# A change to a kernel

A Trainium2 kernel in raw Bass. Each change is traced through the code before it is run; then its result is given, and at the end why.

## The inputs

From the reference program:

~~~python
D_MODEL = 2048
BATCH = 1
SEQ = 256
DEPTH = 1
GMLP_CHUNK = 128
GMLP_GROUPS = 4
GMLP_GROUP_DIM = 128
GMLP_WIDTH = GMLP_GROUPS * GMLP_GROUP_DIM
DN_HEADS = 8
DN_HEAD_DIM = 128
DN_WIDTH = DN_HEADS * DN_HEAD_DIM
DN_CONV = 4
DN_CHUNK = 64
XA_HEADS = 4
XA_HEAD_DIM = 128
XA_WIDTH = XA_HEADS * XA_HEAD_DIM
N_MEM = 256
MIX_WIDTH = GMLP_WIDTH + DN_WIDTH + XA_WIDTH
EPS = 1e-6
SEG_WIDTHS = (GMLP_WIDTH, GMLP_WIDTH, GMLP_WIDTH,
              DN_WIDTH, DN_WIDTH, DN_WIDTH, DN_WIDTH, DN_HEADS, DN_HEADS,
              XA_WIDTH, XA_WIDTH)
IN_WIDTH = sum(SEG_WIDTHS)
SPLIT_POINTS = tuple(sum(SEG_WIDTHS[:i + 1]) for i in range(len(SEG_WIDTHS) - 1))
CHUNK = 64
Q_BLOCK = 2 * CHUNK
HEAD_DIM = 128
SB_HEADS = 8
FOX_HEADS = 8
SB_WIDTH = SB_HEADS * HEAD_DIM
FOX_WIDTH = FOX_HEADS * HEAD_DIM
IN_SPLITS = [SB_WIDTH, SB_WIDTH, SB_WIDTH,
             FOX_WIDTH, FOX_WIDTH, FOX_WIDTH,
             FOX_HEADS,
             D_MODEL, D_MODEL]
PEER_HEADS = 8
def setup_inputs(seed=0):
    out = dict(first_inputs(seed))
    for name, value in second_inputs(seed + 1).items():
        if name != "x":
            out[name + "_2"] = value
    return out
def setup_inputs(seed=0):
    import zlib
    import numpy as np
    out = dict(_drawn_inputs(seed))
    spreads = {}
    factors = {'mem_norm_g': 4.917,
     'norm_mix_gain_2': 2.681,
     'norm_final_gain_2': 7.358,
     'norm_ffn_gain_2': 4.768}
    for name, (base, spread) in spreads.items():
        noise = np.random.default_rng([zlib.crc32(name.encode()), seed]).standard_normal(out[name].shape)
        drawn = base * np.exp(spread * noise) if base else spread * noise
        out[name] = __import__('jax').numpy.asarray(drawn.astype(out[name].dtype))
    for name, factor in factors.items():
        out[name] = (out[name] * factor).astype(out[name].dtype)
    return out
~~~

## The kernel

This version passes the check below. Parts that the changes do not touch are left out, as marked.

~~~python
import concourse.bass as bass
from concourse import mybir
from concourse.alu_op_type import AluOpType as ALU
from contextlib import ExitStack
F32 = mybir.dt.float32
F32R = mybir.dt.float32r
U32 = mybir.dt.uint32
ACT = mybir.ActivationFunctionType
AX = mybir.AxisListType.X
P = 128
D = 2048
KT = D // P
S = 256
TT = S // P
EPS = 1e-6
SCALE = float(P) ** -0.5
NEG_INF = -1e30
DN_HEADS = 8
HEADS = 8
XA_HEADS = 4
GROUPS = 4
CHUNK = 64
CHUNKS = S // CHUNK
LEVELS = 6
TAPS = 4
TOPK = 16
RING = 4
HALF = KT // 2
ONEHOTS = 16
GATE_GROUPS = (1, 1, 2) * 4
KV_UNITS, IN_UNITS, OUT_UNITS, IN2_UNITS, BR_UNITS = 8, 52, KT, 80, KT // 2 * 2
EXPERT_CHUNKS = 8
CHUNK_UNITS = 2 * KT
U_KV = 0
U_IN = U_KV + KV_UNITS
U_OUT = U_IN + IN_UNITS
U_IN2 = U_OUT + OUT_UNITS
U_BR = U_IN2 + IN2_UNITS
U_OUT2 = U_BR + BR_UNITS
U_Q = U_OUT2 + OUT_UNITS
U_EXP = U_Q + OUT_UNITS
U_END = U_EXP + EXPERT_CHUNKS * CHUNK_UNITS
AHEAD = 3
IDENT, ONES, TRI_LE, TRI_LT, TRI_GT, C64_LE, C64_GT, IOTA, LEVEL0 = range(9)
NCONST = LEVEL0 + LEVELS
G_MEM, G_LN, G_FINAL, G_MIX, G_FFN, G_OUT = range(6)
def shape_constants():
    import numpy as np
    a, b = np.arange(P)[:, None], np.arange(P)[None, :]
    same = (a // CHUNK) == (b // CHUNK)
    rows = [a == b, a >= 0 * b, a <= b, a < b, a > b, same & (a <= b), same & (a > b), 0 * a + b]
    for lev in range(LEVELS):
        s = 1 << lev
        rows.append((a // (2 * s) == b // (2 * s)) & (a // s < b // s))
    return np.ascontiguousarray(np.stack([(r + 0 * b).astype(np.float32) for r in rows], 1))
def expert_order():
    order = [("up", e) for e in range(AHEAD)] + [("down", 0)]
    for e in range(AHEAD, EXPERT_CHUNKS):
        order += [("up", e), ("down", e - AHEAD + 1)]
    return order + [("down", e) for e in range(EXPERT_CHUNKS - AHEAD + 1, EXPERT_CHUNKS)]
ORDER = expert_order()
def first_unit(kind, e):
    return U_EXP + KT * ORDER.index((kind, e))
class Chain:
    def __init__(self, eng, sem):
        self.eng, self.sem, self.n, self.steps = eng, sem, 0, 0
    def __call__(self, ins):
        ins.then_inc(self.sem, 1)
        self.n = self.n + 1
        self.steps += 1
        self.eng.wait_ge(self.sem, self.n)
    def loop(self, start, end, per, body):
        base, s0 = self.n, self.steps
        with self.eng.Fori(start, end) as i:
            self.n = i * per + (base - start * per)
            body(i)
        assert self.steps - s0 == per, (self.steps - s0, per)
        self.n = base + (end - start) * per
def program(nc, ap, out, g_dram):
    ctx = ExitStack()
    with ctx:
        base = [16512]
        def at(name, shape, off, dt=F32):
            return nc.alloc_sbuf_tensor_at(name, shape, dt, offset=off)
        def take(nbytes):
            off = base[0]
            base[0] += (nbytes + 31) // 32 * 32
            assert base[0] <= 229344, base[0]
            return off
        def sem(name):
            return ctx.enter_context(nc.semaphore(name))
        K = 1024
# ... lines 93 to 95 left out
        X = at("X", [P, KT, S], take(16 * K))
# ... lines 97 to 109 left out
        A = lambda k: o_A + int(k * K)
        def c(n):
            return cst[:, n, :]
        ab_bias, a_log, f_bias, eps = small[:, 16:32], small[:, 32:40], small[:, 40:48], small[:, 9:10]
        ident = c(IDENT)
        ones = c(ONES)
        mixed = at("mixed", [P, KT, S], A(0))
        qkv = at("qkv", [P, 24, S], A(16))
# ... lines 118 to 132 left out
        wst = at("wst", [P, GROUPS, P], o_T + 10 * K)
        bs_row = at("bs_row", [1, GROUPS * P], o_T + 12 * K)
        kbg = at("kbg", [P, 16, P], o_hi)
        kd = at("kd", [P, 16, P], o_hi + 8 * K)
        at_ = at("at_", [P, 16, P], o_lo)
        ait = at("ait", [P, 16, P], o_lo + 8 * K)
        pt = at("pt", [P, 16, P], o_T)
        qt = at("qt", [P, 16, P], o_T + 8 * K)
        dec = at("dec", [P, 16, P], A(40))
        xt = at("xt", [P, 16, P], A(48))
        expr = at("expr", [P, 8, S], A(48))
        st = [at("st0", [P, 8, P], A(48)), at("st1", [P, 8, P], A(56))]
        vn = at("vn", [P, 8, P], A(52))
        odn = at("odn", [P, 8, S], o_lo)
        odn_sq = at("odn_sq", [P, 8, S], o_T)
        odn_rs = at("odn_rs", [P, 8, S], A(40))
        vb = at("vb", [P, 16, P], A(32))
        kcd = at("kcd", [P, 16, P], A(24))
        sm = A(64.5)
        nx = at("nx", [P, 16], sm)
        rs = at("rs", [P, 16], sm + 64)
        gbt = at("gbt", [P, TT, 2, 8], sm + 128)
        gcol = at("gcol", [P, TT, 2, 8], sm + 256)
        ecol = at("ecol", [P, TT, 2, 8], sm + 384)
        bex = at("bex", [P, TT, 8], sm + 512)
        gc8 = at("gc8", [8, S], sm + 640)
# ... lines 159 to 164 left out
        qk_rs = at("qk_rs", [P, 8, S], o_T + 8 * K)
# ... lines 166 to 207 left out
        banks = ctx.enter_context(nc.psum_tensor("banks", [P, 8, 512], F32))
        unit_ps = banks[:, 0:2, :]
        ps = banks[:, 2:8, :]
        psf = ps.rearrange("p b n -> p (b n)")
        ps_a = banks[:, 4:8, :].rearrange("p b n -> p (b n)")
        ps_b = banks[:, 0:4, :].rearrange("p b n -> p (b n)")
# ... lines 214 to 220 left out
        conv_y, conv_used = sem("conv_y"), sem("conv_used")
        signals = {}
        def sg(name):
            if name not in signals:
                signals[name] = sem(name)
            return signals[name]
        def gated(e):
            up = hid_upper if e < EXPERT_CHUNKS - 2 else (xhi, xlo)[e % 2]
            return up, hid_lower[e % 3]
        GH = HEADS // 2
        SCORES = GH * 3 * P
# ... lines 232 to 234 left out
        def pq(g):
            two = banks[:, 6:8, :] if g % 2 == 0 else banks[:, 0:2, :]
            return two[:, 0, :], two[:, 1, :]
        block = ctx.enter_context(nc.Block())
        @block.sync
        def _(sp):
            sp.dma_start(mem_in[:], ap["mem"]).then_inc(mem_ld, 16)
            sp.dma_start(cst[:], ap["consts"]).then_inc(cst_in, 16)
            sp.dma_start(gains[:], ap["gains"]).then_inc(cst_in, 16)
            sp.dma_start(cw[:], ap["conv"]).then_inc(cst_in, 16)
            sp.dma_start(wab[:], ap["w_abf"]).then_inc(cst_in, 16)
            sp.dma_start(small[:, 0:1], ap["dn_g"]).then_inc(cst_in, 16)
            sp.dma_start(small[:, 1:9], ap["gmlp_ln"]).then_inc(cst_in, 16)
            sp.dma_start(small[:, 16:48], ap["head_rows"]).then_inc(cst_in, 16)
            sp.dma_start(X[:], ap["x"]).then_inc(x_ld, 16)
            def load(src, u0, i, j):
                lead = i * 8 + (2 * (u0 + j) - 6)
                if not (isinstance(lead, int) and lead <= 0):
                    sp.wait_ge(lo_ready, lead)
                n = i * RING + j
                sp.dma_start(raw[:, j, :, :].rearrange("p k m -> p (k m)"),
                             src[bass.ds(n, 1)].rearrange("a p n -> p (a n)")).then_inc(raw_in[j], 16)
            def stream(src, n, u0, first=0):
                with sp.Fori(first, n // RING) as i:
                    for j in range(RING):
                        load(src, u0, i, j)
            for i in range(KV_UNITS // RING):
                for j in range(RING):
                    load(ap["w_kv"], U_KV, i, j)
            stream(ap["w_in"], 24, U_IN)
            sp.wait_ge(sg("xa_out"), 1)
            sp.dma_start(wst[:], ap["ws"]).then_inc(ws_ld, 16)
            sp.dma_start(bs_row[:], ap["bs"]).then_inc(ws_ld, 16)
            stream(ap["w_in"], IN_UNITS, U_IN, 24 // RING)
            for j in range(RING):
                load(ap["w_out"], U_OUT, 0, j)
            stream(ap["w_out"], OUT_UNITS, U_OUT, 1)
            stream(ap["w_in2"], IN2_UNITS, U_IN2)
            stream(ap["w_br"], BR_UNITS, U_BR)
            stream(ap["w_out2"], OUT_UNITS, U_OUT2)
            sp.wait_ge(lin_lo2, 2 * 6)
            sp.dma_start(skt[:], ap["sub_keys"]).then_inc(sk_ld, 16)
            stream(ap["w_q"], OUT_UNITS, U_Q)
            stream(ap["w_exp"], EXPERT_CHUNKS * CHUNK_UNITS, U_EXP)
        @block.gpsimd
        def _(pool):
            def lower(n):
                with pool.Fori(0, n) as i:
                    for j in range(RING):
                        for h in range(2):
                            s = (2 * j + h) % 4
                            pool.wait_ge(hi_ready, i * 8 + (2 * j + h + 1))
                            pool.tensor_tensor(wlo[:, s, :, :], raw[:, j, h * HALF:(h + 1) * HALF, :],
                                               whi[:, s, :, :].bitcast(F32), ALU.subtract).then_inc(lo_ready, 1)
            lower(U_END // RING)
        @block.scalar
        def _(act):
            step = Chain(act, a_chain)
            def conv_unit(i, u0, d):
                j = d % RING
                act.wait_ge(raw_in[j], i * 16 + 16 * ((u0 + d) // RING + 1))
                for h in range(2):
                    lead = i * 8 + (2 * (u0 + d) + h - 3)
                    if not (isinstance(i, int) and lead <= 0):
                        act.wait_ge(pe_half, lead)
                    act.activation(whi[:, (2 * j + h) % 4, :, :], raw[:, j, h * HALF:(h + 1) * HALF, :],
                                   ACT.Copy).then_inc(hi_ready, 1)
            def segment(u0, n, body=None, first=False, after=None):
                def run(i):
                    for j in range(RING):
                        if u0 + j + 1 < U_END or not isinstance(i, int):
                            conv_unit(i, u0, j + 1)
                        if body:
                            body(i, j, u0)
                        if after and j in after:
                            after[j]()
                if after:
                    assert n == RING
                    return run(0)
                if first:
                    run(0)
                with act.Fori(1 if first else 0, n // RING) as i:
                    run(i)
            def into(dst, func):
                def body(i, j, u0):
                    act.wait_ge(pe_half, i * 8 + (2 * (u0 + j) + 2))
                    act.activation(dst[:, bass.ds(i * RING + j, 1), :], unit_ps[:, j % 2:j % 2 + 1, 0:S], func
                                   ).then_inc(evac[j % 2], 1)
                return body
            def wait_units(u):
                act.wait_ge(evac[0], u // 2)
                act.wait_ge(evac[1], u // 2)
            def norm_squares(n, src):
                for q in range(4):
                    act.activation(T16[:, 4 * q:4 * q + 4, :], src[:, 4 * q:4 * q + 4, :], ACT.Square).then_inc(norm_sq, 1)
            def residual_segment(n, u0):
                segment(u0, 8)
                for q in range(4):
                    act.wait_ge(evac[0], (u0 + 4 * q + 4) // 2)
                    act.wait_ge(evac[1], (u0 + 4 * q + 4) // 2)
                    act.activation(T16[:, 4 * q:4 * q + 4, :], X[:, 4 * q:4 * q + 4, :], ACT.Square).then_inc(norm_sq, 1)
                    if q < 1 or (q < 2 and u0 + KT < U_END):
                        segment(u0 + 8 + 4 * q, 4)
                    elif q == 1:
                        segment(u0 + 12, 4, after={3: lambda: None})
            def rsqrt_of(dst, sums, n):
                step(act.activation(dst, sums, ACT.Ln, scale=1.0 / n, bias=eps))
                return act.activation(dst, dst, ACT.Exp, scale=-0.5)
            def norm_root(n):
                act.wait_ge(norm_sum, n + 1)
                if n == 0:
                    act.wait_ge(sg("eps_set"), 1)
                rsqrt_of(rstd[:], psf[:, 0:S], D).then_inc(norm_std, 1)
            def upper(ready, src=T16):
                for q in range(4):
                    act.wait_ge(*ready[q])
                    act.activation(xhi[:, 4 * q:4 * q + 4, :], src[:, 4 * q:4 * q + 4, :], ACT.Copy).then_inc(lin_hi, 1)
            act.wait_ge(cst_in, 16 * 7)
            act.activation(wab_hi[:], wab[:], ACT.Copy).then_inc(sg("wab_hi"), 1)
            act.wait_ge(mem_ld, 16)
            norm_squares(0, mem_in)
# ... lines 356 to 373 left out
            act.activation(decay[:], a_log, ACT.Exp).then_inc(sg("softplus"), 1)
            act.activation(gbt[:, :, 1, :], gbt[:, :, 1, :], ACT.Sigmoid).then_inc(sg("beta"), 1)
            act.wait_ge(sg("xa_max"), 1)
            for n in range(8):
# ... lines 378 to 382 left out
            act.wait_ge(sg("ln_centred"), 1)
            act.activation(vsq[:], gv[:], ACT.Square).then_inc(sg("ln_sq"), 1)
            segment(U_IN + 24, 4, into(mixed[:, 8:12, :], ACT.Silu))
            act.wait_ge(sg("gcol_in"), 1)
            act.activation(ecol[:], gcol[:], ACT.Exp).then_inc(sg("ecol"), 1)
            def layer_std():
                act.wait_ge(sg("ln_sqsum"), 1)
                rsqrt_of(rstd[:], psf[:, 1536:1536 + S], GROUPS * P).then_inc(sg("ln_std"), 1)
            def head_squares(w):
                if w == 0:
                    act.wait_ge(sg("sgu"), 1)
                act.activation(qk_sq[:], qkv[:, 8 * w:8 * w + 8, :], ACT.Square).then_inc(sg("qk_sq"), 1)
            def head_norms(w):
                act.wait_ge(sg("qk_ss"), w + 1)
                if w:
                    act.wait_ge(sg("qk_scaled"), w)
                rsqrt_of(qk_rs[:].rearrange("p h n -> p (h n)"), ps_a, 1).then_inc(sg("qk_rs"), 1)
            def conv_quad(i, after={}):
                for j in range(RING):
                    conv_unit(i, U_IN + 28, j + 1)
                    if i or j:
                        act.wait_ge(conv_y, i * 4 + j)
                        act.activation(qkv[:, bass.ds(i * RING + (j - 1), 1), :], ycv[:, (j + 1) % 2:(j + 1) % 2 + 1, :], ACT.Silu
                                       ).then_inc(conv_used, 1)
                    if j in after:
                        after[j]()
            conv_quad(0, {1: layer_std})
            conv_quad(1)
            conv_quad(2)
            conv_quad(3, {1: lambda: head_squares(0)})
            conv_quad(4, {1: lambda: head_norms(0), 2: lambda: head_squares(1)})
            conv_quad(5, {2: lambda: head_norms(1)})
            act.wait_ge(conv_y, 24)
            act.activation(qkv[:, 23, :], ycv[:, 1, :], ACT.Silu).then_inc(conv_used, 1)
            act.wait_ge(sg("dec_arg"), 16)
            act.activation(expr[:].rearrange("p h n -> p (h n)"), ps_a, ACT.Exp).then_inc(sg("exp_row"), 1)
            act.activation(dec[:], dec[:], ACT.Exp).then_inc(sg("dec_exp"), 1)
            for g in range(4):
                act.wait_ge(sg("inv_p0"), g + 1)
                act.activation(pt[:, 4 * g:4 * g + 4, :].rearrange("p a n -> p (a n)"), ps[:, g, :], ACT.Copy
                               ).then_inc(sg("inv_upd"), 1)
            with act.Fori(1, LEVELS) as lev:
                for g in range(4):
                    act.wait_ge(sg("inv_x"), lev * 4 + (g - 3))
                    act.activation(xt[:, 4 * g:4 * g + 4, :].rearrange("p a n -> p (a n)"), ps[:, g, :], ACT.Copy
                                   ).then_inc(sg("inv_xc"), 1)
            act.wait_ge(sg("kcd_mm"), 1)
            act.activation(kcd[:].rearrange("p a n -> p (a n)"), psf[:, 0:2048], ACT.Copy, scale=-1.0).then_inc(sg("kcd"), 1)
            for cch in range(CHUNKS):
                cols = slice(cch * CHUNK, (cch + 1) * CHUNK)
                act.wait_ge(sg("o_out"), cch + 1)
                act.activation(odn_sq[:, :, cols], odn[:, :, cols], ACT.Square).then_inc(sg("odn_sq"), 1)
                act.wait_ge(sg("odn_ss"), cch + 1)
                rsqrt_of(odn_rs[:, :, cols], ps[:, 5, :].rearrange("p (h n) -> p h n", h=8), P).then_inc(sg("odn_rs"), 1)
            upper([(sg("mixed_done"), CHUNKS)] * 4, mixed)
            residual_segment(2, U_OUT)
            norm_root(2)
            act.wait_ge(sg("x2_done"), 1)
            norm_squares(3, X)
            norm_root(3)
            upper([(lin_src, 8 + q + 1) for q in range(4)])
            segment(U_IN2, 16, into(sga, ACT.Sigmoid))
            segment(U_IN2 + 16, 16, into(sgb, ACT.Sigmoid))
            act.wait_ge(sg("f_in"), 1)
# ... lines 447 to 458 left out
            for g in range(2):
                act.wait_ge(sg("fx_max"), g + 1)
                for n in range(2 * GH):
                    src = za_g[g][:, n * P:(n + 1) * P] if n < GH else za_g[g][:, GH * P + (n - GH) * S:GH * P + (n - GH + 1) * S]
                    col = slice(2 * GH * g + n, 2 * GH * g + n + 1)
                    act.activation(src, src, ACT.Exp, bias=nfx[:, col], accum_out=rfx[:, col]).then_inc(sg("fx_exp"), 1)
            for g in range(2):
                act.wait_ge(sg("fx_pt_mm"), g + 1)
                act.activation(zb_g[g], at_banks[g][:, 0:SCORES], ACT.Copy).then_inc(sg("fx_pt"), 1)
            upper([(sg("sb_done"), 1), (sg("sb_done"), 2), (sg("fx_done"), 1), (sg("fx_done"), 2)])
            segment(U_BR, BR_UNITS)
# ... lines 470 to 474 left out
            def gather(g16):
                b = g16 % 2
                if g16 >= 2:
                    act.wait_ge(sg(f"gate_store{b}"), g16 // 2 * 16)
                for q in range(4):
                    act.wait_ge(sg("gate_mm"), g16 * 16 + (4 * q + 4))
                    act.activation(gst[:, b, :, 4 * q:4 * q + 4].rearrange("p e t -> p t e"),
                                   ps[:, q, :].rearrange("p (t e) -> p t e", t=4), ACT.Copy).then_inc(sg("gate_out"), 1)
                act.wait_ge(sg("gate_out"), g16 * 4 + 4)
                act.dma_start(g_dram[g16],
                              gst[:, b, :, :].rearrange("p e t -> p (e t)")).then_inc(sg(f"gate_store{b}"), 16)
            def load_gates(e):
                if e:
                    act.wait_ge(sg("gates_used"), 4 * e)
                else:
                    for b in range(2):
                        act.wait_ge(sg(f"gate_store{b}"), 8 * 16)
                act.dma_start(gch[:], g_dram[:, :, e * (KT * 16):(e + 1) * (KT * 16)].rearrange("g p n -> p g n")
                              ).then_inc(sg("gate_in"), 16)
            def exp_gates():
                act.wait_ge(sg("gate_arg"), 1)
                g3 = picks[:, :, 2, :]
                act.activation(g3, g3, ACT.Exp).then_inc(sg("gate_exp"), 1)
# ... lines 498 to 538 left out
        def _(dve):
            step = Chain(dve, v_chain)
            def norm(n, src, gain, dst, low=None, done=None):
                dve.wait_ge(norm_std, n + 1)
                for k in range(KT):
                    ins = dve.scalar_tensor_tensor(dst[:, k, :], src[:, k, :], gains[:, gain, k:k + 1], rstd[:],
                                                   ALU.mult, ALU.mult)
                    if done is None and k % 4 == 3:
                        ins.then_inc(lin_src, 1)
                        if k == 11:
                            lower_half(low, 0)
                if done is not None:
                    ins.then_inc(done, 1)
                else:
                    lower_half(low, 1)
            def lower_half(n, half, src=T16):
                for q in (2 * half, 2 * half + 1):
                    dve.wait_ge(lin_hi, 4 * n + q + 1)
                    dve.tensor_tensor(xlo[:, 4 * q:4 * q + 4, :], src[:, 4 * q:4 * q + 4, :],
                                      xhi[:, 4 * q:4 * q + 4, :].bitcast(F32), ALU.subtract).then_inc((lin_lo, lin_lo2)[half], 1)
            def lower(n, src=T16):
                lower_half(n, 0, src)
                lower_half(n, 1, src)
            def segment(u0, n, body):
                with dve.Fori(0, n // RING) as i:
                    for j in range(RING):
                        dve.wait_ge(pe_half, i * 8 + (2 * (u0 + j) + 2))
                        body(i, j).then_inc(evac[j % 2], 1)
            def blk(t, i, j):
                return t[:, bass.ds(i * RING + j, 1), :]
            def into(dst, scale=None):
                def body(i, j):
                    src = unit_ps[:, j % 2:j % 2 + 1, 0:S]
                    if scale is None:
                        return dve.tensor_copy(blk(dst, i, j), src)
                    return dve.tensor_scalar(blk(dst, i, j), src, scale, None, ALU.mult)
                return body
            def add_to_x(i, j):
                return dve.tensor_tensor(blk(X, i, j), unit_ps[:, j % 2:j % 2 + 1, 0:S], blk(X, i, j), ALU.add)
# ... lines 578 to 607 left out
            step(dve.reciprocal(rs[:, 0:8], rs[:, 0:8]))
            dve.tensor_tensor(xa_p[:], xa_p[:], rs[:, 0:8].unsqueeze(2).broadcast_to([P, 8, S]), ALU.mult).then_inc(sg("xa_norm"), 1)
            dve.wait_ge(sg("xa_pt_mm"), 1)
            dve.tensor_copy(xa_pt[:].rearrange("p h a n -> p (h a n)"), psf[:, 1024:3072]).then_inc(sg("xa_pt"), 1)
            dve.wait_ge(sg("xa_out"), 1)
            dve.tensor_tensor(mixed[:, 12:16, :].rearrange("p h n -> p (h n)"), psf[:, 0:1024],
                              mixed[:, 12:16, :].rearrange("p h n -> p (h n)"), ALU.mult).then_inc(sg("xa_done"), 1)
            dve.wait_ge(sg("ln_sum"), 1)
            step(dve.tensor_scalar(mean[:], psf[:, 1024:1024 + S], 1.0 / (GROUPS * P), None, ALU.mult))
            dve.tensor_tensor(gv[:], gv[:], mean[:].unsqueeze(1).broadcast_to([P, GROUPS, S]), ALU.subtract).then_inc(sg("ln_centred"), 1)
            dve.wait_ge(ws_ld, 32)
            dve.tensor_tensor(wst[:], wst[:], c(TRI_LE).unsqueeze(1).broadcast_to([P, GROUPS, P]), ALU.mult).then_inc(sg("ws_masked"), 1)
            dve.wait_ge(sg("gsum_mm"), 1)
            step(dve.tensor_copy(gc8[:], psf[0:8, 512:512 + S]))
            step(dve.tensor_copy(bt8[:], psf[0:8, 256:512]))
            dve.tensor_copy(gcol[:].rearrange("p a b h -> p (a b h)"), psf[:, 768:800]).then_inc(sg("gcol_in"), 1)
            dve.wait_ge(sg("ecol"), 1)
            step(dve.tensor_tensor(bex[:], gbt[:, :, 1, :], ecol[:, :, 0, :], ALU.mult))
            dve.wait_ge(sg("stage_zero"), 1)
            def conv(i):
                for j in range(RING):
# ... lines 629 to 634 left out
                    if j >= 2 or i:
                        dve.wait_ge(conv_used, i * 4 + (j - 1))
                    step(dve.tensor_scalar(y, s[:, 0:S], w(0), None, ALU.mult))
                    for k in range(1, TAPS):
# ... lines 639 to 641 left out
                        else:
                            ins.then_inc(conv_y, 1)
            def scale_heads(w):
                t = qkv[:, 8 * w:8 * w + 8, :]
                dve.wait_ge(sg("qk_rs"), w + 1)
                dve.scalar_tensor_tensor(t, qk_rs[:], (SCALE, 1.0)[w], t, ALU.mult, ALU.mult).then_inc(sg("qk_scaled"), 1)
            conv(0)
            dve.wait_ge(sg("ln_std"), 1)
            step(dve.tensor_tensor(gv[:], gv[:], rstd[:].unsqueeze(1).broadcast_to([P, GROUPS, S]), ALU.mult))
            for g in range(GROUPS):
                ins = dve.tensor_scalar(gv[:, g, :], gv[:, g, :], small[:, 1 + g:2 + g], small[:, 5 + g:6 + g], ALU.mult, ALU.add)
            ins.then_inc(sg("ln_out"), 1)
            conv(1)
            dve.wait_ge(sg("v_t"), 1)
# ... lines 656 to 667 left out
            v4 = lambda t: t[:].rearrange("p (h a) n -> p h a n", a=2)
            pk = ps_b.rearrange("p (h a n) -> p h a n", h=8, a=2)
            dve.wait_ge(sg("row_bc"), 1)
            for h in range(8):
                for t in range(TT):
                    dve.tensor_scalar(dec[:, 2 * h + t, :], ps_a[:, h * S + t * P:h * S + (t + 1) * P],
                                      gcol[:, t, 0, h:h + 1], 0.0, ALU.subtract, ALU.min).then_inc(sg("dec_arg"), 1)
            dve.wait_ge(sg("k_t"), 1)
            for t in range(TT):
                step(dve.tensor_tensor(v4(kbg)[:, :, t, :], pk[:, :, t, :], bex[:, t, :].unsqueeze(2).broadcast_to([P, 8, P]), ALU.mult))
                ins = dve.tensor_tensor(v4(kd)[:, :, t, :], pk[:, :, t, :], ecol[:, t, 1, :].unsqueeze(2).broadcast_to([P, 8, P]), ALU.mult)
                if t == 0:
                    step(ins)
                else:
                    ins.then_inc(sg("k_tok"), 1)
            dve.wait_ge(sg("dec_exp"), 1)
            step(dve.tensor_tensor(dec[:], dec[:], c(C64_LE).unsqueeze(1).broadcast_to([P, 16, P]), ALU.mult))
            dve.wait_ge(sg("kk"), 1)
            dve.tensor_tensor(f3(at_), ps_a, f3(dec), ALU.mult).then_inc(sg("kk_out"), 1)
            dve.wait_ge(sg("v_dt"), 1)
            for t in range(TT):
                ins = dve.tensor_tensor(v4(vb)[:, :, t, :], pk[:, :, t, :], gbt[:, t, 1, :].unsqueeze(2).broadcast_to([P, 8, P]), ALU.mult)
                if t == 0:
                    step(ins)
                else:
                    ins.then_inc(sg("v_tok"), 1)
            dve.wait_ge(sg("qk"), 1)
            dve.tensor_tensor(f3(ait), ps_a, f3(dec), ALU.mult).then_inc(sg("qk_out"), 1)
            dve.wait_ge(sg("exp_row"), 1)
            step(dve.tensor_copy(egl[:], expr[:].rearrange("p h (c n) -> p h c n", n=CHUNK)[:, :, :, CHUNK - 1]))
            qf = qkv[:, 0:8, :].rearrange("p h n -> p (h n)")
            step(dve.tensor_tensor(qf, qf, expr[:].rearrange("p h n -> p (h n)"), ALU.mult))
            dve.wait_ge(sg("beta_bc"), 1)
            dve.wait_ge(sg("kk_out"), 1)
            four = lambda t, g: t[:, 4 * g:4 * g + 4, :]
            flat4 = lambda t, g: four(t, g).rearrange("p a n -> p (a n)")
            for g in range(4):
                step(dve.tensor_tensor(flat4(at_, g), ps_b[:, g * 512:(g + 1) * 512], flat4(at_, g), ALU.mult))
                step(dve.tensor_tensor(four(dec, g), four(at_, g), c(LEVEL0).unsqueeze(1).broadcast_to([P, 4, P]), ALU.mult))
                dve.tensor_tensor(four(qt, g), ident.unsqueeze(1).broadcast_to([P, 4, P]), four(dec, g), ALU.subtract).then_inc(sg("inv_q0"), 1)
            dve.wait_ge(sg("inv_q0"), 4)
            for g in range(4):
                dve.tensor_tensor(four(dec, g), four(at_, g), c(LEVEL0 + 1).unsqueeze(1).broadcast_to([P, 4, P]), ALU.mult).then_inc(sg("inv_a"), 1)
            def level(lev, last=False):
                if not last:
                    for g in range(4):
                        m = cst[:, bass.ds(lev + (LEVEL0 + 1), 1), :].broadcast_to([P, 4, P])
                        dve.wait_ge(sg("inv_x"), lev * 4 + (g - 3))
                        dve.tensor_tensor(four(dec, g), four(at_, g), m, ALU.mult).then_inc(sg("inv_a"), 1)
                for g in range(4):
                    dve.wait_ge(sg("inv_pq"), lev * 4 + (g - 3))
                    step(dve.tensor_tensor(flat4(pt, g), flat4(pt, g), pq(g)[0], ALU.subtract))
                    dve.tensor_tensor(flat4(qt, g), flat4(qt, g), pq(g)[1], ALU.subtract).then_inc(sg("inv_upd"), 1)
            step.loop(1, LEVELS - 1, 4, level)
            level(LEVELS - 1, last=True)
            def finish(cch):
                cols = slice(cch * CHUNK, (cch + 1) * CHUNK)
                o, gate = odn[:, :, cols], mixed[:, 4:12, cols]
                dve.wait_ge(sg("odn_rs"), cch + 1)
                step(dve.scalar_tensor_tensor(o, o, small[:, 0:1], odn_rs[:, :, cols], ALU.mult, ALU.mult))
                dve.tensor_tensor(gate, gate, o, ALU.mult).then_inc(sg("mixed_done"), 1)
            for cch in range(CHUNKS):
                po = CHUNK * (cch % 2)
# ... lines 731 to 733 left out
                if cch < CHUNKS - 1:
                    dve.wait_ge(sg("ds_mm"), cch + 1)
                    if cch == 0:
                        dve.tensor_copy(st[1][:].rearrange("p h n -> p (h n)"), psf[:, 1536:2560]).then_inc(sg("state"), 1)
                    else:
                        for h in range(8):
                            ins = dve.scalar_tensor_tensor(st[(cch + 1) % 2][:, h, :], st[cch % 2][:, h, :], egl[:, h, cch:cch + 1],
                                                           psf[:, 1536 + h * P:1536 + (h + 1) * P], ALU.mult, ALU.add)
                        ins.then_inc(sg("state"), 1)
                dve.wait_ge(sg("o_mm"), cch + 1)
                dve.tensor_copy(odn[:, :, cch * CHUNK:(cch + 1) * CHUNK], ps[:, 2, :].rearrange("p (h n) -> p h n", h=8)
                                ).then_inc(sg("o_out"), 1)
                if cch:
                    finish(cch - 1)
            finish(CHUNKS - 1)
            lower(2, mixed)
            segment(U_OUT, OUT_UNITS, add_to_x)
            norm(2, X, G_FINAL, X, done=sg("x2_done"))
            dve.wait_ge(sg("x2_done"), 1)
            norm(3, X, G_MIX, T16, 3)
            dve.wait_ge(lin_lo2, 8)
            dve.wait_ge(sg("f_mm"), 1)
            dve.tensor_copy(f8[:], psf[0:8, 0:S]).then_inc(sg("f_row"), 1)
            dve.wait_ge(sg("f_t"), 1)
            dve.tensor_tensor(fcol[:], psf[:, S:S + 16].rearrange("p (a n) -> p a n", a=TT),
                              f_bias.unsqueeze(1).broadcast_to([P, TT, 8]), ALU.add).then_inc(sg("f_in"), 1)
            dve.wait_ge(sg("f_ln"), 1)
            dve.scalar_tensor_tensor(fcol[:], fcol[:], 0.0, fl[:], ALU.min, ALU.subtract).then_inc(sg("f_col"), 1)
# ... lines 762 to 785 left out
            def keep_values(g, moved, kept):
                dve.wait_ge(moved, g + 1)
                dve.tensor_copy(values(g), at_banks[g][:, 0:GH * S]).then_inc(kept, 1)
# ... lines 789 to 807 left out
            for g in range(2):
# ... lines 809 to 812 left out
                step(dve.tensor_tensor(l0(fa), l0(fa), rfx[:, n:n + GH].unsqueeze(2).broadcast_to([P, GH, P]), ALU.mult))
                dve.tensor_tensor(l1(fa), l1(fa), rfx[:, n + GH:n + 2 * GH].unsqueeze(2).broadcast_to([P, GH, S]), ALU.mult).then_inc(sg("fx_p"), 1)
            for g in range(2):
                keep_values(g, sg("fx_vt_mm"), sg("fx_vt"))
# ... lines 817 to 835 left out
            def top16(vals, idx, src):
                work = rest[:, 0:src.shape[-1]]
                step(dve.max(vals[:, 0:8], src))
                step(dve.max_index(idx[:, 0:8], vals[:, 0:8], src))
                step(dve.match_replace(work, vals[:, 0:8], src, -3.0e38))
                step(dve.max(vals[:, 8:16], work))
                step(dve.max_index(idx[:, 8:16], vals[:, 8:16], work))
# ... lines 843 to 888 left out
            def onehots(g16):
                for b8 in range(0, ONEHOTS, 8):
                    if not isinstance(g16, int):
                        dve.wait_ge(sg("gate_mm"), g16 * ONEHOTS + (b8 + 8 - ONEHOTS))
                    row = sel[:, 1:2, bass.ds(g16 * ONEHOTS + b8, 8)].rearrange("p a n -> p (a n)")
                    dve.tensor_tensor(oh2[:, b8:b8 + 8, :], c(IOTA).unsqueeze(1).broadcast_to([P, 8, P]),
                                      row.unsqueeze(2).broadcast_to([P, 8, P]), ALU.is_equal).then_inc(sg("oh2"), 1)
                    for b in range(b8, b8 + 8):
                        col = lambda a: sel[:, a, bass.ds(g16 * ONEHOTS + b, 1)]
                        dve.tensor_scalar(oh1[:, b, :], c(IOTA), col(0), col(2), ALU.is_equal, ALU.mult).then_inc(sg("oh"), 1)
# ... lines 899 to 934 left out
        def _(pe):
            def mm(o, lhsT, rhs, start=True, stop=True, **k):
                return nc.tensor.matmul(o, lhsT, rhs, start=start, stop=stop, **k)
# ... lines 938 to 960 left out
            def segment(u0, n, paired=False, hi=xhi, lo=xlo, ready=None):
                first = int(ready is not None)
                for j in range(2 * first):
                    unit_body(u0, j, hi, lo, u0 // 2, paired, ready)
                with pe.Fori(first, n // 2) as i:
                    for j in range(2):
                        unit_body(i * 2 + u0, j, hi, lo, i + u0 // 2, paired)
            def norm_sums(n, quarters=range(4)):
                for q in quarters:
                    pe.wait_ge(norm_sq, 4 * n + q + 1)
                    for k in range(4 * q, 4 * q + 4):
                        z = mm(psf[:, 0:S], ones, T16[:, k, :], k == 0, k == KT - 1)
                if q == 3:
                    z.then_inc(norm_sum, 1)
            def residual_segment(n, u0, hi=xhi, lo=xlo, ready=None):
                segment(u0, 12, False, hi, lo, ready)
                norm_sums(n, (0, 1))
                segment(u0 + 12, 4, False, hi, lo)
                norm_sums(n, (2, 3))
            def tr(o, i, idn=None):
                return nc.tensor.transpose(o, i, ident if idn is None else idn)
# ... lines 982 to 991 left out
            def narrow(col, n, done):
                for k in range(KT):
                    mm(psf[0:n, 0:S], wab_hi[:, k, col:col + n], xhi[:, k, :], k == 0, False)
                    mm(psf[0:n, 0:S], wab_hi[:, k, col:col + n], xlo[:, k, :], False, False)
                    z = mm(psf[0:n, 0:S], wab_lo[:, k, col:col + n], xhi[:, k, :], False, k == KT - 1)
                z.then_inc(done, 1)
            def by_token(rows, n, done):
                for t in range(TT):
                    z = tr(psf[:, S + t * n:S + (t + 1) * n], rows[:, t * P:(t + 1) * P], ident[0:n, 0:n])
                z.then_inc(done, 1)
# ... lines 1002 to 1066 left out
            def head_sums(w):
                pe.wait_ge(sg("qk_sq"), w + 1)
                for h in range(8):
                    z = mm(ps_a[:, h * S:(h + 1) * S], ones, qk_sq[:, h, :])
                z.then_inc(sg("qk_ss"), 1)
            segment(U_IN + 40, 4)
            pe.wait_ge(sg("gmlp_out"), 1)
            head_sums(0)
            segment(U_IN + 44, 4)
            pe.wait_ge(sg("qk_rs"), 1)
            head_sums(1)
            segment(U_IN + 48, 4)
            pe.wait_ge(evac[0], U_OUT // 2)
            pe.wait_ge(evac[1], U_OUT // 2)
            pe.wait_ge(sg("qk_scaled"), 2)
            for n in range(16):
                z = tr(ps_b[:, n * P:(n + 1) * P], qkv[:, 8 + n // 2, (n % 2) * P:(n % 2 + 1) * P])
            z.then_inc(sg("k_t"), 1)
            def rows(dst, src, done):
                for h in range(8):
                    z = mm(dst[:, h * S:(h + 1) * S], ident[0:8, h:h + 1].to_broadcast([8, P]), src[:, :])
                z.then_inc(done, 1)
            pe.wait_ge(sg("gcol_in"), 1)
            rows(ps_a, gc8, sg("row_bc"))
            pe.wait_ge(sg("k_tok"), 1)
            pe.wait_ge(conv_used, 24)
            for n in range(16):
                z = tr(ps_b[:, n * P:(n + 1) * P], qkv[:, 16 + n // 2, (n % 2) * P:(n % 2 + 1) * P])
            z.then_inc(sg("v_dt"), 1)
            pe.wait_ge(sg("exp_row"), 1)
            for n in range(16):
                kk = qkv[:, 8 + n // 2, (n % 2) * P:(n % 2 + 1) * P]
                z = mm(ps_a[:, n * P:(n + 1) * P], kk, kk)
            z.then_inc(sg("kk"), 1)
            pe.wait_ge(sg("kk_out"), 1)
            for n in range(16):
                sl = slice((n % 2) * P, (n % 2 + 1) * P)
                z = mm(ps_a[:, n * P:(n + 1) * P], qkv[:, 8 + n // 2, sl], qkv[:, n // 2, sl])
            z.then_inc(sg("qk"), 1)
            pe.wait_ge(sg("v_tok"), 1)
            rows(ps_b, bt8, sg("beta_bc"))
            for g in range(4):
                if g == 0:
                    pe.wait_ge(sg("inv_q0"), 4)
                for n in range(4 * g, 4 * g + 4):
                    z = tr(ps[:, g, (n % 4) * P:(n % 4 + 1) * P], qt[:, n, :])
                z.then_inc(sg("inv_p0"), 1)
            pe.wait_ge(sg("inv_upd"), 4)
            with pe.Fori(1, LEVELS) as lev:
# ... lines 1116 to 1131 left out
            for n in range(16):
                z = mm(psf[:, n * P:(n + 1) * P], kbg[:, n, :], qt[:, n, :])
            z.then_inc(sg("kcd_mm"), 1)
            pe.wait_ge(sg("kcd"), 1)
            def out_sums(cch):
                pe.wait_ge(sg("odn_sq"), cch + 1)
                if cch:
                    pe.wait_ge(sg("odn_rs"), cch)
                mm(ps[:, 5, :], ones, odn_sq[:, :, cch * CHUNK:(cch + 1) * CHUNK]).then_inc(sg("odn_ss"), 1)
            for cch in range(CHUNKS):
                t, po = cch // 2, CHUNK * (cch % 2)
                pr = slice(po, po + CHUNK)
                if cch:
                    pe.wait_ge(sg("state"), cch)
                for h in range(8):
                    o = psf[pr, h * P:(h + 1) * P]
                    z = mm(o, qt[pr, 2 * h + t, pr], vb[pr, 2 * h + t, :], True, cch == 0)
                    if cch:
                        z = mm(o, kcd[:, 2 * h + t, pr], st[cch % 2][:, h, :], False, True)
# ... lines 1151 to 1156 left out
                if cch:
                    out_sums(cch - 1)
                    pe.wait_ge(sg("o_out"), cch)
                for h in range(8):
                    o = ps[:, 2, h * CHUNK:(h + 1) * CHUNK]
# ... lines 1162 to 1179 left out
            def wait_units(u):
                pe.wait_ge(evac[0], u // 2)
                pe.wait_ge(evac[1], u // 2)
            wait_units(U_BR)
            pe.wait_ge(sg("cumf"), 1)
            def values_by_token(v, g, done):
                for n in range(2 * GH):
                    z = tr(at_banks[g][:, n * P:(n + 1) * P], v[:, GH * g + n // 2, (n % 2) * P:(n % 2 + 1) * P])
                z.then_inc(done, 1)
            def weighted_values(g, done):
                w = zb_g[g]
                for h in range(GH):
                    o = at_banks[g][:, (GH + h) * S:(GH + h + 1) * S]
                    mm(o, vtk[:, GH * g + h, 0, :], w[:, h * S:(h + 1) * S], True, False)
                    z = mm(o[:, P:S], vtk[:, GH * g + h, 1, :], w[:, GH * S + h * P:GH * S + (h + 1) * P], False, True)
                z.then_inc(done, 1)
            tile1 = lambda t, h: t[:, GH * S + h * P:GH * S + (h + 1) * P]
            for g in range(2):
# ... lines 1198 to 1213 left out
            def logits(g):
                pe.wait_ge(sg("sb_vt"), g + 1)
                for h in range(GH):
                    pick = ident[0:8, GH * g + h:GH * g + h + 1]
                    b = at_banks[g]
                    for t, o, n in ((0, b[:, h * P:(h + 1) * P], P), (1, b[:, GH * P + h * S:GH * P + (h + 1) * S], S)):
                        sl = slice(t * P, (t + 1) * P)
                        mm(o, qb[:, GH * g + h, sl], kb[:, GH * g + h, 0:n], True, False)
                        mm(o, cf8[:, sl], pick.to_broadcast([8, n]), False, False)
                        z = mm(o, pick.to_broadcast([8, P]), ft8[:, 0:n], False, True)
                z.then_inc(sg("fx_logits"), 1)
# ... lines 1225 to 1257 left out
            def transpose_picks():
                pe.wait_ge(sg("picked"), TT)
                for t in range(TT):
                    for a in range(3):
                        z = tr(psf[:, 2048 + (4 * t + a) * P:2048 + (4 * t + a + 1) * P], picks[:, t, a, :])
                z.then_inc(sg("picks_t"), 1)
            def gates(g16):
                for q in range(4):
                    if g16:
                        pe.wait_ge(sg("gate_out"), g16 * 4 + (q - 3))
                    if q % 2 == 0:
                        pe.wait_ge(sg("oh2"), g16 * 2 + (q // 2 + 1))
                    for b in range(4 * q, 4 * q + 4):
                        pe.wait_ge(sg("oh"), g16 * 16 + (b + 1))
                        mm(ps[:, q, (b % 4) * P:(b % 4 + 1) * P], oh2[:, b, :], oh1[:, b, :]).then_inc(sg("gate_mm"), 1)
# ... lines 1273 to 1291 left out
def kernel(**inputs):
# ... lines 1293 to 1295 left out
    def units(w):
        k, n = w.shape
        return w.reshape(k // P, P, n // P, P).transpose(2, 1, 0, 3).reshape(n // P, P, k)
    def features(x):
        return x.T.reshape(KT, P, S).transpose(1, 0, 2)
    def column(v):
        return v.reshape(-1, P).T
# ... lines 1303 to 1309 left out
    qa, ka, va, qb, kb, vb, fl, ga, gb = (w2[:, cuts2[i]:cuts2[i + 1]] for i in range(9))
# ... lines 1311 to 1340 left out
    ap = {k: nc.dram_tensor(f"in_{k}", v.shape, mybir.dt.from_np(v.dtype), kind="ExternalInput").ap() for k, v in arrays.items()}
    out = nc.dram_tensor("out", (P, KT, S), F32, kind="ExternalOutput").ap()
    g_dram = nc.dram_tensor("gates", (16, P, P * 16), F32, kind="Internal").ap()
# ... lines 1344 to 1348 left out
~~~

## The check

Each version is built for the chip and then run in the instruction-level simulator with its race detector on. The run must end, and the outputs must be finite and agree with the reference within bounds. A version can fail by a data race, a semaphore race, a deadlock, NaN or inf, wrong values, a read of memory that it has not written, or a refusal by the build. The simulator fills memory that was never written with NaN and refuses most reads of bytes that still belong to an earlier tile.

## Change 1, to the kernel above

~~~diff
--- before.py
+++ after.py
@@ -278,15 +278,19 @@
             stream(ap["w_exp"], EXPERT_CHUNKS * CHUNK_UNITS, U_EXP)
         @block.gpsimd
         def _(pool):
-            def lower(n):
-                with pool.Fori(0, n) as i:
+            def lower(u0, u1):
+                with pool.Fori(u0 // RING, u1 // RING) as i:
                     for j in range(RING):
                         for h in range(2):
                             s = (2 * j + h) % 4
                             pool.wait_ge(hi_ready, i * 8 + (2 * j + h + 1))
                             pool.tensor_tensor(wlo[:, s, :, :], raw[:, j, h * HALF:(h + 1) * HALF, :],
                                                whi[:, s, :, :].bitcast(F32), ALU.subtract).then_inc(lo_ready, 1)
-            lower(U_END // RING)
+            lower(0, U_OUT)
+            pool.wait_ge(sg("exp_row"), 1)
+            pool.wait_ge(sg("qk"), 1)
+            pool.tensor_tensor(qkv[:, 0:8, :], qkv[:, 0:8, :], expr[:], ALU.mult).then_inc(sg("q_decayed"), 1)
+            lower(U_OUT, U_END)
         @block.scalar
         def _(act):
             step = Chain(act, a_chain)
@@ -417,6 +421,14 @@
             act.wait_ge(sg("dec_arg"), 16)
             act.activation(expr[:].rearrange("p h n -> p (h n)"), ps_a, ACT.Exp).then_inc(sg("exp_row"), 1)
             act.activation(dec[:], dec[:], ACT.Exp).then_inc(sg("dec_exp"), 1)
+            act.wait_ge(sg("k_t"), 1)
+            for n in range(16):
+                h, t = n // 2, n % 2
+                act.activation(kd[:, n, :], ps_b[:, n * P:(n + 1) * P], ACT.Copy, scale=ecol[:, t, 1, h:h + 1]).then_inc(sg("kd"), 1)
+            act.wait_ge(sg("v_dt"), 1)
+            for n in range(16):
+                h, t = n // 2, n % 2
+                act.activation(vb[:, n, :], ps_b[:, n * P:(n + 1) * P], ACT.Copy, scale=gbt[:, t, 1, h:h + 1]).then_inc(sg("vb"), 1)
             for g in range(4):
                 act.wait_ge(sg("inv_p0"), g + 1)
                 act.activation(pt[:, 4 * g:4 * g + 4, :].rearrange("p a n -> p (a n)"), ps[:, g, :], ACT.Copy
@@ -430,11 +442,9 @@
             act.activation(kcd[:].rearrange("p a n -> p (a n)"), psf[:, 0:2048], ACT.Copy, scale=-1.0).then_inc(sg("kcd"), 1)
             for cch in range(CHUNKS):
                 cols = slice(cch * CHUNK, (cch + 1) * CHUNK)
-                act.wait_ge(sg("o_out"), cch + 1)
-                act.activation(odn_sq[:, :, cols], odn[:, :, cols], ACT.Square).then_inc(sg("odn_sq"), 1)
                 act.wait_ge(sg("odn_ss"), cch + 1)
                 rsqrt_of(odn_rs[:, :, cols], ps[:, 5, :].rearrange("p (h n) -> p h n", h=8), P).then_inc(sg("odn_rs"), 1)
-            upper([(sg("mixed_done"), CHUNKS)] * 4, mixed)
+            upper([(sg("mixed_done"), 1)] + [(sg("mixed_done"), CHUNKS)] * 3, mixed)
             residual_segment(2, U_OUT)
             norm_root(2)
             act.wait_ge(sg("x2_done"), 1)
@@ -674,29 +684,15 @@
                                       gcol[:, t, 0, h:h + 1], 0.0, ALU.subtract, ALU.min).then_inc(sg("dec_arg"), 1)
             dve.wait_ge(sg("k_t"), 1)
             for t in range(TT):
-                step(dve.tensor_tensor(v4(kbg)[:, :, t, :], pk[:, :, t, :], bex[:, t, :].unsqueeze(2).broadcast_to([P, 8, P]), ALU.mult))
-                ins = dve.tensor_tensor(v4(kd)[:, :, t, :], pk[:, :, t, :], ecol[:, t, 1, :].unsqueeze(2).broadcast_to([P, 8, P]), ALU.mult)
-                if t == 0:
-                    step(ins)
-                else:
-                    ins.then_inc(sg("k_tok"), 1)
+                dve.tensor_tensor(v4(kbg)[:, :, t, :], pk[:, :, t, :], bex[:, t, :].unsqueeze(2).broadcast_to([P, 8, P]), ALU.mult).then_inc(sg("kbg"), 1)
             dve.wait_ge(sg("dec_exp"), 1)
             step(dve.tensor_tensor(dec[:], dec[:], c(C64_LE).unsqueeze(1).broadcast_to([P, 16, P]), ALU.mult))
             dve.wait_ge(sg("kk"), 1)
             dve.tensor_tensor(f3(at_), ps_a, f3(dec), ALU.mult).then_inc(sg("kk_out"), 1)
-            dve.wait_ge(sg("v_dt"), 1)
-            for t in range(TT):
-                ins = dve.tensor_tensor(v4(vb)[:, :, t, :], pk[:, :, t, :], gbt[:, t, 1, :].unsqueeze(2).broadcast_to([P, 8, P]), ALU.mult)
-                if t == 0:
-                    step(ins)
-                else:
-                    ins.then_inc(sg("v_tok"), 1)
             dve.wait_ge(sg("qk"), 1)
             dve.tensor_tensor(f3(ait), ps_a, f3(dec), ALU.mult).then_inc(sg("qk_out"), 1)
             dve.wait_ge(sg("exp_row"), 1)
             step(dve.tensor_copy(egl[:], expr[:].rearrange("p h (c n) -> p h c n", n=CHUNK)[:, :, :, CHUNK - 1]))
-            qf = qkv[:, 0:8, :].rearrange("p h n -> p (h n)")
-            step(dve.tensor_tensor(qf, qf, expr[:].rearrange("p h n -> p (h n)"), ALU.mult))
             dve.wait_ge(sg("beta_bc"), 1)
             dve.wait_ge(sg("kk_out"), 1)
             four = lambda t, g: t[:, 4 * g:4 * g + 4, :]
@@ -741,8 +737,10 @@
                                                            psf[:, 1536 + h * P:1536 + (h + 1) * P], ALU.mult, ALU.add)
                         ins.then_inc(sg("state"), 1)
                 dve.wait_ge(sg("o_mm"), cch + 1)
-                dve.tensor_copy(odn[:, :, cch * CHUNK:(cch + 1) * CHUNK], ps[:, 2, :].rearrange("p (h n) -> p h n", h=8)
-                                ).then_inc(sg("o_out"), 1)
+                o_, sq = (t[:, :, cch * CHUNK:(cch + 1) * CHUNK] for t in (odn, odn_sq))
+                dve.tensor_copy(o_, ps[:, 2, :].rearrange("p (h n) -> p h n", h=8)).then_inc(sg("o_out"), 1)
+                dve.wait_ge(sg("o_out"), cch + 1)
+                dve.tensor_tensor(sq, o_, o_, ALU.mult).then_inc(sg("odn_sq"), 1)
                 if cch:
                     finish(cch - 1)
             finish(CHUNKS - 1)
@@ -1076,34 +1074,36 @@
             pe.wait_ge(sg("qk_rs"), 1)
             head_sums(1)
             segment(U_IN + 48, 4)
+            def rows(dst, src, done):
+                for h in range(8):
+                    z = mm(dst[:, h * S:(h + 1) * S], ident[0:8, h:h + 1].to_broadcast([8, P]), src[:, :])
+                z.then_inc(done, 1)
+            pe.wait_ge(sg("gcol_in"), 1)
+            pe.wait_ge(sg("qk_rs"), 2)
+            rows(ps_a, gc8, sg("row_bc"))
             pe.wait_ge(evac[0], U_OUT // 2)
             pe.wait_ge(evac[1], U_OUT // 2)
             pe.wait_ge(sg("qk_scaled"), 2)
             for n in range(16):
                 z = tr(ps_b[:, n * P:(n + 1) * P], qkv[:, 8 + n // 2, (n % 2) * P:(n % 2 + 1) * P])
             z.then_inc(sg("k_t"), 1)
-            def rows(dst, src, done):
-                for h in range(8):
-                    z = mm(dst[:, h * S:(h + 1) * S], ident[0:8, h:h + 1].to_broadcast([8, P]), src[:, :])
-                z.then_inc(done, 1)
-            pe.wait_ge(sg("gcol_in"), 1)
-            rows(ps_a, gc8, sg("row_bc"))
-            pe.wait_ge(sg("k_tok"), 1)
-            pe.wait_ge(conv_used, 24)
-            for n in range(16):
-                z = tr(ps_b[:, n * P:(n + 1) * P], qkv[:, 16 + n // 2, (n % 2) * P:(n % 2 + 1) * P])
-            z.then_inc(sg("v_dt"), 1)
             pe.wait_ge(sg("exp_row"), 1)
             for n in range(16):
                 kk = qkv[:, 8 + n // 2, (n % 2) * P:(n % 2 + 1) * P]
                 z = mm(ps_a[:, n * P:(n + 1) * P], kk, kk)
             z.then_inc(sg("kk"), 1)
+            pe.wait_ge(sg("kd"), 16)
+            pe.wait_ge(sg("kbg"), 2)
+            pe.wait_ge(conv_used, 24)
+            for n in range(16):
+                z = tr(ps_b[:, n * P:(n + 1) * P], qkv[:, 16 + n // 2, (n % 2) * P:(n % 2 + 1) * P])
+            z.then_inc(sg("v_dt"), 1)
             pe.wait_ge(sg("kk_out"), 1)
             for n in range(16):
                 sl = slice((n % 2) * P, (n % 2 + 1) * P)
                 z = mm(ps_a[:, n * P:(n + 1) * P], qkv[:, 8 + n // 2, sl], qkv[:, n // 2, sl])
             z.then_inc(sg("qk"), 1)
-            pe.wait_ge(sg("v_tok"), 1)
+            pe.wait_ge(sg("vb"), 16)
             rows(ps_b, bt8, sg("beta_bc"))
             for g in range(4):
                 if g == 0:
@@ -1138,6 +1138,7 @@
                 if cch:
                     pe.wait_ge(sg("odn_rs"), cch)
                 mm(ps[:, 5, :], ones, odn_sq[:, :, cch * CHUNK:(cch + 1) * CHUNK]).then_inc(sg("odn_ss"), 1)
+            pe.wait_ge(sg("q_decayed"), 1)
             for cch in range(CHUNKS):
                 t, po = cch // 2, CHUNK * (cch % 2)
                 pr = slice(po, po + CHUNK)
~~~

### Trace

1. Hunks, in order.
- Pool: `lower(0, U_OUT)`, waits on `exp_row` and `qk`, a multiply of `qkv[:, 0:8, :]` by `expr` raising `q_decayed`, then `lower(U_OUT, U_END)`.
- ScalarE: 16 copies from `ps_b` into `kd` and 16 into `vb`, with per-partition scales; semaphores `kd`, `vb`.
- ScalarE: the square into `odn_sq` removed; first quarter of `upper` waits on `mixed_done` 1.
- VectorE: `kd`, `vb` and query products removed; `kbg` now signals its own semaphore.
- VectorE: a product `o_ * o_` into `odn_sq` after `o_out`.
- PE: `rows(ps_a, gc8, ...)` moved before the evac waits; `kk` before `v_dt`; waits on `kd` 16, `kbg` 2, `vb` 16.
- PE: a wait on `q_decayed` 1 before the chunk loop.

2. Pool loop counts. U_KV=0, U_IN=8, U_OUT=60, U_END=60+16+80+16+16+16+256=460. The loops run i=0..14 and 15..114, so 115 trips as before. Trip 0 waits for `hi_ready` 1..8, trip 14 for 113..120, trip 15 for 121 upward. Units 0..59 are converted before the chunk work, since `conv_quad(5)` reaches unit 8+28+20+4=60. Pool therefore reaches the query multiply without needing anything later. The stream split closes.

3. Legality of the multiply. Operands `qkv[:, 0:8, :]` and `expr` are both [128, 8, 256] in SBUF, so Pool touches no PSUM. `expr` is written by ScalarE before `exp_row`; the queries are last read by PE in the `qk` product. Both are waited for, so the input side closes.

4. Who next writes those bytes? `expr = at("expr", [P, 8, S], A(48))` takes 8 KiB, A(48) to A(56). `xt = at("xt", [P, 16, P], A(48))` takes the same 8 KiB. `st0` (A(48), 4 KiB) and `vn` (A(52), 4 KiB) lie there too. Does anything hold ScalarE's `xt` write until Pool has read `expr`?

5. ScalarE writes `xt[:, 4 * g:4 * g + 4, :]` after `wait_ge(sg("inv_x"), lev * 4 + (g - 3))`; at lev=1, g=0 that is 2-1=1... corrected: 4+(0-3)=1. For g=3 it is 4, and at lev=5, g=3 it is 20. `inv_x` comes from PE, whose level loop follows `pe.wait_ge(sg("inv_upd"), 4)`. Those four increments are ScalarE's `pt` copies, made after `inv_p0`, which follows `inv_q0` 4 from VectorE and `beta_bc`.

6. Before the change VectorE read `expr` twice, each inside `step(...)`, before any `inv_q0`, so `inv_x` implied both reads were complete. `egl` keeps that order. The query multiply has left that queue. Its only signal is `q_decayed`, and the only waiter is `pe.wait_ge(sg("q_decayed"), 1)`, after all five levels and after `kcd`.

7. Could another Pool signal carry the order? Pool otherwise raises only `lo_ready`. The units before U_OUT give 120 increments, all before the multiply. Increment 121 follows it, but PE needs that only at the U_OUT segment. The level lines of PE are left out in part, yet the diff adds no wait for the new semaphore there. So Pool's read of A(48)..A(56) and ScalarE's first `xt` write have no edge between them. Both descend from `qk` or earlier work, on separate branches. This is an unordered read and write of the same SBUF.

8. `kd` and `kbg`. After `k_t`, VectorE reads `pk`, a view of `ps_b` (banks 0..3), for `kbg` t=0 and t=1. ScalarE waits for the same `k_t` and reads `ps_b[:, n*P:(n+1)*P]`, n=0 in bank 0, n=7 in bank 1, n=15 in bank 3. ScalarE reaches this after two 2048-element exponentials, but nothing makes it wait for `kbg`, nor VectorE for `kd`. The Trainium skill's PSUM page states that two different engines reading one bank and quadrant at once collide, reads included. A second unordered pair, whose overlap depends on timing.

9. `kd` bytes: o_hi+8K, previously `xhi`-area data whose PE readers finished before `k_t`; PE waits for 16 copies before overwriting `ps_b`. `kbg` 2 covers both VectorE reads. `vb` is A(32)..A(40), over `qkv` heads 16..23; PE's transposes of those end in `v_dt`, which ScalarE awaits, and the `conv_used` 24 wait stays. `rows(ps_b, bt8)` waits for `vb` 16. The scales `ecol` and `gbt` are [P,1] columns written long before. Closed.

10. Moved `rows(ps_a, ...)`: banks 4..7. The previous content, `head_sums(1)`, is read by ScalarE and ends at `qk_rs` 2, now waited for. Unit output uses banks 0..1. `gcol_in` covers `gc8`. `kk` still overwrites `ps_a` only after `exp_row`, which follows `dec_arg` 16. Nothing open.

11. Deadlock question: `v_dt` needs `kd` 16 and `kbg` 2, each needing only `k_t` and earlier work. `kk_out` needs `dec_exp`, raised before ScalarE's `kd` copies. `qk` needs `kk_out`; `vb` needs `v_dt`; `beta_bc` needs `vb`. Pool's multiply needs `qk` and `exp_row`. No cycle.

12. `odn_sq`: VectorE waits for its own `o_out` cch+1 (1..4) before squaring, then raises `odn_sq` 1..4, which `out_sums` awaits. `pt`, under `odn_sq`, has no reader after the levels. For `upper`, quarter 0 reads `mixed[:, 0:4, :]`, outside `finish`'s 4:12, and writes o_hi..+4K over `kbg`, whose reader ended at `kcd_mm`. Both hold.

13. Weighing: values, counts and legality look sound. Two unordered pairs remain: Pool reading `expr` against ScalarE writing `xt`, and the two readers of banks 0..3 after `k_t`, reached earlier; both are present on every schedule as a missing edge. Both belong to the same class, so the race detector is expected to report a data race.

Verdict before the run: it fails with a data race (chance of passing: 6 in 100).

### Result

The version failed with a data race.

~~~text
PsumBankConflict: PSUM bank conflict (core 0): Activation READ(banks) and the earlier DVE READ(banks) both use PSUM bank 0, partitions 0-31, and nothing orders them: the earlier instruction is DVE instruction #220 and engine Activation is only synchronized with DVE instructions through #218.
Prior Instruction I-4043 : DVE TensorTensor out=[dt.float32@kbg_82_set+128:[[2048, 128], [256, 8], [1, 128]]] in=[dt.float32@banks_set+128:[[4096, 128], [256, 8], [1, 128]], dt.float32@bex_104_set+8:[[16, 128], [1, 8], [0, 128]]] op=AluOpType.mult  update:S[kbg]++1
Current Instruction I-1210 : ACT Activation wait:S[k_t]>=1 out=[dt.float32@kd_83_set:[[2048, 128], [1, 128]]] in=[dt.float32@banks_set:[[4096, 128], [1, 128]], 0, dt.float32@ecol_103_set+8:[[32, 128], [1, 1]], 0] func=ActivationFunctionType.Copy  update:S[kd]++1
~~~

## Trying a fix

Step 8 found this: DVE #220, the t=1 `kbg` read, and ScalarE I-1210, the first `kd` copy, share bank 0; Activation knows DVE only through #218. ScalarE must await `kbg` 2. Step 7's `xt` gap and the shortened `lin_hi` ordering over `odn` need waits too.

~~~diff
--- before.py
+++ after.py
@@ -423,4 +423,5 @@
             act.activation(dec[:], dec[:], ACT.Exp).then_inc(sg("dec_exp"), 1)
             act.wait_ge(sg("k_t"), 1)
+            act.wait_ge(sg("kbg"), 2)
             for n in range(16):
                 h, t = n // 2, n % 2
@@ -434,4 +435,5 @@
                 act.activation(pt[:, 4 * g:4 * g + 4, :].rearrange("p a n -> p (a n)"), ps[:, g, :], ACT.Copy
                                ).then_inc(sg("inv_upd"), 1)
+            act.wait_ge(sg("q_decayed"), 1)
             with act.Fori(1, LEVELS) as lev:
                 for g in range(4):
@@ -745,4 +747,5 @@
                     finish(cch - 1)
             finish(CHUNKS - 1)
+            dve.wait_ge(sg("mixed_done"), CHUNKS)
             lower(2, mixed)
             segment(U_OUT, OUT_UNITS, add_to_x)
~~~

The two `kbg` reads now finish before any `kd` copy, and Pool's read of `expr` before any `xt` write; later `st0` and `vn` writes inherit that order. VectorE's last `odn` read finishes before `xlo` is written. No cycle arises: `kbg` needs `k_t` and earlier work, `q_decayed` needs `qk` and `exp_row`, and `mixed_done` 4 precedes the lowering. A hidden fault in the left-out lines remains the main risk. Chance of passing: 84 in 100.

The patched version passed the check.

The run confirms that the patched version passes in the simulator; it was not run on a chip. The `kbg` wait cures the reported conflict and gives up the overlap of the `kd` copies with the `kbg` products. The `q_decayed` wait closes step 7's gap and holds the `xt` copies behind Pool's multiply. The `mixed_done` wait rests on `xlo` lying over `odn`, a guess at left-out lines. No run tested a hunk alone.

## Why change 1 failed

The deciding rule is the Trainium skill's PSUM page: two engines on one bank and quadrant at once collide, reads included. A shared `k_t` orders each reader after the transposes and leaves the two readers unordered. Before the change both products stood on VectorE's queue, so one engine read those banks.

A chip would be exposed too: the page measures ScalarE-read with VectorE-read raising the error, with mostly wrong data returned, when the streams overlap.

The trace in hindsight. The forecast was right, and step 8 decided it. Step 13 named two pairs and put the reported one as reached earlier. The other, Pool reading `expr` against ScalarE writing `xt` (steps 4 to 7), was not reported by either run; the patched version orders it, and step 7 rested partly on left-out PE lines.

Step 12 weighs what the first quarter of `upper` reads and writes, but not that `lin_hi` 9 then implies `mixed_done` 1 instead of 4 for VectorE's `lower(2, mixed)`. The patched version waits for 4 there; no run shows whether that wait is needed.

To carry over. When work on one PSUM bank and quadrant is split between VectorE and ScalarE behind a single ready semaphore, check that one engine's access waits for the other's, since two reads conflict there too, even of disjoint columns.
